# Recurrent mixer layer with short convolution, memory attention and gated feed-forward

A Trainium2 kernel in Tile, and a series of changes to it. Each change is traced through the code, then its result is given.

The kernel runs five phases over 2048 prompt tokens and 64 sample tokens: input projections with a short convolution, a chunked recurrent mixer, attention over 256 memory slots, the feed-forward up-projection, and the down-projection. Large products split each fp32 operand into a high and a low F32R part and accumulate several PE products in PSUM; ScalarE and VectorE make most of the splits, softmax and norms (GpSimd takes the power in `rstd`), SP issues loads and GpSimd most stores. `phase3` walks 16 chunks of 128 tokens with generators (`score`, `yout`, `sums`) stepped by hand; each normalised chunk waits in `todo` until `x2_T` transposes it into `x2T`. `phase4` runs 3 passes of 22 units on a block scheme of half-size operands (`T1` to `T4`, `B11`, `B21`, `B22`), in pools on the bytes that `phase3` gave up. Dependency tracking orders the engines, pool slots bound the overlap, and `manual_schedule` keeps the listed engines in code order.

## The inputs

The reference program's inputs, by name, type and shape:

~~~text
x_prompt: float32 [1, 2048, 1024]
x_sample: float32 [1, 64, 1024]
mem_prompt: float32 [1, 256, 1024]
cache_mem_k: float32 [1, 1, 256, 4, 256]
cache_mem_v: float32 [1, 1, 256, 4, 256]
state_conv: float32 [1, 1, 2, 512]
state_mlstm_C: float32 [1, 1, 4, 128, 128]
state_mlstm_n: float32 [1, 1, 4, 128]
state_mlstm_m: float32 [1, 1, 4]
state_ffn_conv: float32 [1, 1, 2, 5632]
norm_mix_pre: float32 [1, 1024]
w_in: float32 [1, 1024, 3592]
b_gates: float32 [1, 8]
conv_w: float32 [1, 3, 512]
mlstm_norm_w: float32 [1, 512]
w_out: float32 [1, 1024, 1024]
norm_mix_post: float32 [1, 1024]
norm_mem_pre: float32 [1, 1024]
norm_mem_kv: float32 [1, 1024]
w_mq: float32 [1, 1024, 1024]
w_mk: float32 [1, 1024, 1024]
w_mv: float32 [1, 1024, 1024]
w_mo: float32 [1, 1024, 1024]
norm_mem_post: float32 [1, 1024]
norm_ffn_pre: float32 [1, 1024]
w_up: float32 [1, 1024, 5632]
ffn_conv_w: float32 [1, 3, 5632]
w_down: float32 [1, 2816, 1024]
norm_ffn_post: float32 [1, 1024]
~~~

## The kernel

This version passes the check below. Parts that the changes do not touch are left out, as marked.

~~~python
from contextlib import ExitStack
import concourse.bass as bass
import concourse.tile as tile
from concourse import mybir
from concourse.masks import make_identity
F32 = mybir.dt.float32
F32R = mybir.dt.float32r
AF = mybir.ActivationFunctionType
ALU = mybir.AluOpType
AX = mybir.AxisListType
PSUM = bass.MemoryType.PSUM
P = 128
D = 1024
KT = 8
NP_TOK = 2048
NS_TOK = 64
T = NP_TOK + NS_TOK
NT = 17
H = 4
HD = 128
NR = NT * H
NF = 22
NM = 256
EPS = 1e-6
KSC = 128.0 ** -0.5
VW = HD + 1
KVO = H * VW + 512 + 512
THIRDS = [[(0, 384), (384, 384)], [(768, 384), (1152, 256)], [(1408, 384), (1792, 320)]]
GROUPS = [(0, 392), (392, 384), (776, 384), (1160, 384)]
NB = 352
NPASS = T // (2 * NB)
PARTS = [3, 3, 4, 4, 4, 4]
CG = dict(mix=0, mem=8, kv=16, ffn=24, mnw=32, cw=36, fw=48)
CST_W = 48 + 132
def tw(j):
    return P if j < 16 else NS_TOK
class Aligned:
    def __init__(self, pool):
        self.pool = pool
    def tile(self, shape, dtype, **kw):
        n = 1
        for d in shape[1:]:
            n *= d
        m = -(-n // 16) * 16
        if m == n:
            return self.pool.tile(list(shape), dtype, **kw)
        t = self.pool.tile([shape[0], m], dtype, **kw)[:, :n]
        if len(shape) == 3:
            return t.rearrange("p (a b) -> p a b", b=shape[2])
        if len(shape) == 4:
            return t.rearrange("p (a b c) -> p a b c", b=shape[2], c=shape[3])
        return t
class Prog:
    def __init__(self, tc, a, o):
        self.tc, self.nc, self.a, self.o = tc, tc.nc, a, o
    def dma(self, out, in_):
        self.nc.sync.dma_start(out=out, in_=in_)
    def store(self, out, in_):
        self.nc.gpsimd.dma_start(out=out, in_=in_)
    def pool(self, es, name, bufs=1, side=None, space=None):
        kw = dict(name=name, bufs=bufs, reuse_waits="tile")
        if side:
            kw["side"] = side
        if space is not None:
            kw["space"] = space
        pool = es.enter_context(self.tc.tile_pool(**kw))
        return pool if space is not None else Aligned(pool)
    def raw(self, src, shape=(P, D)):
        t = self.rawp.tile(list(shape), F32, tag="raw", name="raw", bufs=3)
        self.dma(t, src)
        return t
    def rstd(self, pool, ss, n, rows=P, tag="rs"):
        nc = self.nc
        v = pool.tile([P, 8], F32, tag=tag + "v", name=tag + "v", bufs=2)
        nc.vector.tensor_scalar(out=v[:rows, :n], in0=ss, scalar1=1.0 / D, scalar2=EPS, op0=ALU.mult, op1=ALU.add)
        r = pool.tile([P, 8], F32, tag=tag + "r", name=tag + "r", bufs=2)
        nc.gpsimd.tensor_tensor(out=r[:rows, :n], in0=v[:rows, :n], in1=self.mhalf[:rows, :n], op=ALU.pow)
        return r
    def split(self, hi, lo, src, eng=None):
        nc = self.nc
        nc.scalar.copy(hi, src)
        (eng or nc.vector).tensor_tensor(out=lo, in0=src, in1=hi.bitcast(F32), op=ALU.subtract)
    def split_g(self, hi, lo, src, g):
        nc = self.nc
        nc.scalar.activation(hi, src, AF.Copy, scale=g)
        nc.vector.scalar_tensor_tensor(out=lo, in0=src, scalar=g, in1=hi.bitcast(F32), op0=ALU.mult, op1=ALU.subtract)
# ... lines 87 to 93 left out
    def mm2(self, out, pairs, first=True, last=True):
        nc = self.nc
        n = len(pairs)
        for i, (l2, rh, rl) in enumerate(pairs):
            l2 = l2.rearrange("p two t -> p (two t)")
            nc.tensor.matmul(out, lhsT=l2, rhs=rh, start=(first and i == 0), stop=False)
            nc.tensor.matmul(out, lhsT=l2, rhs=rl, start=False, stop=(last and i == n - 1))
    def fold(self, dst, src):
        nc = self.nc
        nc.scalar.copy(dst, src[NS_TOK:P])
        nc.vector.tensor_tensor(out=dst, in0=src[0:NS_TOK], in1=dst, op=ALU.add)
    def build(self):
        tc, nc = self.tc, self.nc
        with ExitStack() as es:
            cp = self.pool(es, "const")
            self.pool(es, "edge", side="right").pool.tile([P, 8], F32, name="edge")
            self.rawp = self.pool(es, "raw", side="right")
            self.ident = cp.tile([P, P], F32, name="ident")
            make_identity(nc, self.ident)
            self.ones = cp.tile([P, P], F32, name="ones")
            nc.vector.memset(self.ones, 1.0)
            sm = cp.tile([P, 16 + 2 * NT], F32, name="small")
# ... lines 116 to 118 left out
            self.cst = cp.tile([P, CST_W], F32, name="cst")
            self.dma(self.cst, self.a["cst"])
            self.dma(self.bg, self.a["bg"].partition_broadcast(P))
            self.G = cp.tile([P, NT, 8], F32, name="G")
            self.aT = cp.tile([P, NR], F32, name="aT")
            self.em = cp.tile([P, NR], F32, name="em")
            self.wsb = cp.tile([P, NR], F32, name="wsb")
            self.wcb = cp.tile([P, NR], F32, name="wcb")
# ... lines 127 to 151 left out
    def phase1(self):
        tc, nc, a = self.tc, self.nc, self.a
        cst = self.cst
        with ExitStack() as es:
# ... lines 156 to 165 left out
            def load_w(i, parts=1):
                wh = wa.tile([P, KT, P], F32R, tag="wh", name="wh", bufs=3)
                wl = wa.tile([P, KT, P], F32R, tag="wl", name="wl", bufs=3)
# ... lines 169 to 174 left out
            def load_wb(g):
                c0, n = GROUPS[g]
                res = []
                for k in range(KT):
                    raw = wb.tile([P, 392], F32, tag="braw", name="braw", bufs=4)
                    self.dma(raw[:, :n], a["wB%d" % g][k])
                    bh = wb.tile([P, 392], F32R, tag="bh", name="bh", bufs=12)
                    bl = wb.tile([P, 392], F32R, tag="bl", name="bl", bufs=12)
# ... lines 183 to 185 left out
            xsm = st.tile([P, KT, 2, NS_TOK], F32R, name="xsm")
            class Chunk:
                pass
            def load_chunk(t0, n):
                ch = Chunk()
                ch.t0, ch.n, ch.r, ch.js = t0, n, None, None
                if (t0, n) in (THIRDS[0][0], THIRDS[1][1]):
                    ch.xs = xs = xq.tile([P, 2, KT, 384], F32R, tag="xs", name="xs", bufs=1)
                else:
                    ch.xs = xs = xp.tile([P, 2, KT, 384], F32R, tag="xs", name="xs", bufs=2)
                for k in range(KT):
                    raw = st.tile([P, 384], F32, tag="xraw", name="xraw", bufs=6)
# ... lines 198 to 203 left out
            def load_r(ch):
                t0, n = ch.t0, ch.n
                js = range(t0 // P, (t0 + n + P - 1) // P)
                ss = ev.tile([P, 4], F32, tag="ss", name="ss", bufs=2)
                if js[-1] == 16:
                    nc.vector.memset(ss, 0.0)
                for j in js:
                    w = tw(j)
                    xt = st.tile([P, D], F32, tag="xt", name="xt", bufs=2)
# ... lines 213 to 215 left out
            def need_r(ch):
# ... lines 217 to 225 left out
                pr = pa.tile([P, 512], F32, tag="aux", name="pr")
                for j in js:
                    w = tw(j)
                    dg = ev.tile([P, P], F32, tag="dg", name="dg", bufs=2)
# ... lines 230 to 232 left out
                ch.r = ev.tile([P, 384], F32, tag="rb", name="rb", bufs=3)
                nc.scalar.copy(ch.r[:, :n], pr[:, :n])
                ch.r2 = ev.tile([P, 384], F32, tag="r2", name="r2", bufs=3)
                nc.scalar.activation(ch.r2[:, :n], pr[:, :n], AF.Square)
            uh = ev.tile([P, 4, 2], F32, name="uh")
            us = ev.tile([P, 4, 2], F32, name="us")
            nc.vector.memset(uh, 0.0)
            self.dma(us, a["sconv"])
            def mmA(w, ch):
                n = ch.n
                pt = ps.tile([P, 512], F32, tag="mm", name="mm")
                self.mm3(pt[:, :n], [(w[0][:, k], w[1][:, k], ch.xs[:, 0, k, :n], ch.xs[:, 1, k, :n]) for k in range(KT)])
                need_r(ch)
                return pt
            def conv(i, chs, ws=None):
                cw = [cst[:, CG["cw"] + i * 3 + j:CG["cw"] + i * 3 + j + 1] for j in range(3)]
                def do_x(w, ch):
                    n = ch.n
                    pt = mmA(w, ch)
                    ch.t1 = t1 = ev.tile([P, 384], F32, tag="t1", name="t1", bufs=2)
                    nc.vector.tensor_tensor(out=t1[:, :n], in0=pt[:, :n], in1=ch.r2[:, :n], op=ALU.mult)
                def do_g(w, ch):
# ... lines 255 to 258 left out
                    u = ev.tile([P, 384 + 4], F32, tag="u", name="u", bufs=2)
# ... lines 260 to 271 left out
                    c = ev.tile([P, 384 + 2], F32, tag="c", name="c", bufs=3)
# ... lines 273 to 280 left out
                def do_b(w, ch):
                    t0, n = ch.t0, ch.n
                    pt = mmA(w, ch)
                    ya = ev.tile([P, 384], F32, tag="ya", name="ya", bufs=2)
# ... lines 285 to 302 left out
            def qproj(i, chs):
                w = load_w(12 + i)
                for ch in chs:
                    t0, n = ch.t0, ch.n
                    pt = mmA(w, ch)
                    qt = ev.tile([P, 384], F32, tag="ya", name="qt", bufs=2)
                    nc.vector.tensor_tensor(out=qt[:, :n], in0=pt[:, :n], in1=ch.r[:, :n], op=ALU.mult)
                    self.store(self.qT[i, :, t0:t0 + n], qt[:, :n])
            def modeB(g, wbs, chs):
                gn = GROUPS[g][1]
                for ch in chs:
                    t0, n, xs = ch.t0, ch.n, ch.xs
                    for s in range(0, n, P):
                        j = (t0 + s) // P
                        w = tw(j)
                        pt = ps.tile([P, 512], F32, tag="mm", name="mmb")
# ... lines 319 to 325 left out
                        if w < P:
                            ft = ev.tile([P, 392], F32, tag="eb", name="ft", bufs=3)
                            self.fold(ft[:w, :gn], pt[:, :gn])
                            pt = ft
                        eb = ev.tile([P, 392], F32, tag="eb", name="eb", bufs=3)
# ... lines 331 to 354 left out
            def mode_b(order, chs):
                nonlocal wbs
                for g in order:
                    if wbs is None or wbs[0] != g:
                        wbs = (g, load_wb(g))
                    modeB(g, wbs[1], chs)
# ... lines 361 to 398 left out
    def gates(self, ev, pa):
        tc, nc, a = self.tc, self.nc, self.a
        G = self.G
        V = nc.vector
# ... lines 403 to 405 left out
        def tl(nm, shape=(P, NT, 4)):
            return ev.tile(list(shape), F32, name=nm)
# ... lines 408 to 429 left out
        pt = pa.tile([P, 512], F32, tag="aux", name="pg")
# ... lines 431 to 442 left out
        pt2 = pa.tile([P, 512], F32, tag="aux", name="pg2")
# ... lines 444 to 468 left out
        pt3 = pa.tile([P, 512], F32, tag="aux", name="pg3")
# ... lines 470 to 476 left out
        pt4 = pa.tile([P, 512], F32, tag="aux", name="pg4")
# ... lines 478 to 482 left out
        pt5 = pa.tile([P, 512], F32, tag="aux", name="pg5")
# ... lines 484 to 487 left out
    def bcast(self, pool, key, name):
        t = pool.tile([P, D], F32, name=name)
        self.dma(t, self.a[key].partition_broadcast(P))
        return t
    def post(self, pool, halves, gb, xt, dst, w=P, tag="po", yn=None, junk=None, pg=False, hold=None):
        nc = self.nc
        ss = pool.tile([P, 2], F32, tag=tag + "ss", name=tag + "ss", bufs=2)
        cut = [slice(i * 512, (i + 1) * 512) for i in range(2)]
        for i, h in enumerate(halves):
            nc.scalar.activation(junk[:w] if junk is not None else yn[:w, cut[i]], h, AF.Square, accum_out=ss[:w, i:i + 1])
        for f in hold or ():
            f()
        for i, h in enumerate(halves):
            (nc.gpsimd if pg else nc.vector).tensor_tensor(out=yn[:w, cut[i]], in0=h, in1=gb[:w, cut[i]], op=ALU.mult)
        nc.vector.tensor_tensor(out=ss[:w, 0:1], in0=ss[:w, 0:1], in1=ss[:w, 1:2], op=ALU.add)
        r = self.rstd(pool, ss[:w, 0:1], 1, rows=w, tag=tag)
        def finish():
            for sl in cut:
                nc.vector.scalar_tensor_tensor(out=yn[:w, sl], in0=yn[:w, sl], scalar=r[:w, 0:1], in1=xt[:w, sl],
                                               op0=ALU.mult, op1=ALU.add)
                if hold is not None:
                    self.dma(dst[:, sl], yn[:w, sl])
            if hold is None:
                self.store(dst, yn[:w])
        if hold is None:
            finish()
        return finish
    def open_wo(self):
        self.wo_es = ExitStack()
        wp = self.wop = self.pool(self.wo_es, "wop", side="right")
        w = wp.tile([P, 7, D], F32R, tag="w", name="wo0")
        w7 = wp.tile([P, D], F32R, tag="w7", name="wo07")
# ... lines 520 to 523 left out
    def open_mem(self):
# ... lines 525 to 527 left out
        self.memx = mp.tile([P, 2, KT, NM], F32R, name="memx")
        ss = mp.tile([P, 2], F32, name="ssm")
# ... lines 530 to 539 left out
    def mem_norm(self, pa):
        nc, mp, r = self.nc, self.mp, self.rmem
        self.rbm = mp.tile([P, NM], F32, name="rbm")
        pr = pa.tile([P, 512], F32, tag="aux", name="prm")
        for j in range(2):
            dg = mp.tile([P, P], F32, tag="dgm", name="dgm", bufs=1)
# ... lines 546 to 548 left out
    def stream(self, pool, src, bufs=2, shape=(P, D), eng=None):
        raw = self.raw(src, shape)
        hi = pool.tile(list(shape), F32R, tag="hi", name="hi", bufs=bufs)
        lo = pool.tile(list(shape), F32R, tag="lo", name="lo", bufs=bufs)
        self.split(hi, lo, raw, eng)
        return hi, lo
    def mem_pieces(self, ps, py_):
        nc, a, mp = self.nc, self.a, self.mp
        n = 2
        for wname, oname, keep in (("wk", "mk", self.mkd), ("wv", "mv", self.mvd)):
            for ct in range(KT):
                hi, lo = self.mw.pop(0)
                i = n - 2
                pt = py_.tile([P, 512], F32, tag="yo", name="pmk") if i in (1, 3) else ps.tile([P, 512], F32, tag="fl", name="pmk")
                self.mm3(pt[:, :NM], [(hi[:, k], lo[:, k], self.memx[:, 0, k], self.memx[:, 1, k]) for k in range(KT)])
                mf = mp.tile([P, NM], F32, tag="mf", name="mf", bufs=2)
# ... lines 565 to 571 left out
    def sample_pieces(self, sm, ps):
        nc, a = self.nc, self.a
        V = nc.vector
        W = NS_TOK
        SC = 1.0 / 16.0
        xt = sm.tile([P, D], F32, tag="big", name="xs1", bufs=2)
        self.dma(xt[:W], self.x1[NP_TOK:T])
        ss = sm.tile([P, 1], F32, name="sss")
        xn = sm.tile([P, D], F32, tag="big", name="xns", bufs=2)
# ... lines 581 to 584 left out
        def ahead():
            nh, kp = todo.pop(0)
            return self.stream(sm, a["wq%d" % nh][2 * kp:2 * kp + 2].rearrange("k p c -> p k c"), shape=(P, 2, 512))
        ws = [ahead(), ahead()]
        yield
        ptx = ps.tile([P, KT, W], F32, tag="fl", name="ptx")
        for k in range(KT):
            nc.tensor.transpose(ptx[:, k], xn[:W, k * P:(k + 1) * P], self.ident[:W, :W])
        xs = sm.tile([P, KT, 2, W], F32R, name="xss")
        xg = sm.tile([P, KT, W], F32, tag="tT", name="xgs", bufs=2)
# ... lines 595 to 598 left out
        qs = sm.tile([P, D], F32, tag="big", name="qs", bufs=2)
        for nh in range(2):
            sl = slice(nh * 512, (nh + 1) * 512)
            pq = ps.tile([P, 512], F32, tag="fl", name="pq")
# ... lines 603 to 611 left out
        ptq = ps.tile([P, KT, W], F32, tag="fl", name="ptq")
        for k in range(KT):
            nc.tensor.transpose(ptq[:, k], qs[:W, k * P:(k + 1) * P], self.ident[:W, :W])
        qTs = sm.tile([P, KT, W], F32, tag="tT", name="qTs", bufs=2)
        V.tensor_copy(qTs, ptq)
        yield
        mx = sm.tile([P, 3, H], F32, name="mxs")
        pp = sm.tile([P, H, NM], F32, tag="big", name="pps", bufs=2)
        for hp in range(2):
            ck = self.raw(a["ckT"][4 * hp:4 * hp + 4].rearrange("k p m -> p k m"), (P, 4, NM))
            sc = ps.tile([P, 2, NM], F32, tag="fl", name="scs")
# ... lines 623 to 636 left out
        ptp = ps.tile([P, KT, W], F32, tag="fl", name="ptp")
        for k in range(KT):
            nc.tensor.transpose(ptp[:, k], pp[:W, k // 2, (k % 2) * P:(k % 2 + 1) * P], self.ident[:W, :W])
        pT = sm.tile([P, KT, W], F32, tag="tT", name="pTs", bufs=2)
# ... lines 641 to 643 left out
        pto = ps.tile([P, KT, W], F32, tag="fl", name="pto")
# ... lines 645 to 648 left out
        ot = sm.tile([P, KT, W], F32, tag="tT", name="ots", bufs=2)
        V.tensor_copy(ot, pto)
        self.store(self.od[:], ot)
        yield
    def phase2(self):
        tc, nc, a = self.tc, self.nc, self.a
        V = nc.vector
        with ExitStack() as es:
            es.callback(self.fl_es.close)
            es.enter_context(tc.manual_schedule(engines={self.pe}))
            ld = self.pool(es, "p2l")
            wp = self.pool(es, "p2w")
            wk = self.pool(es, "p2k")
            l2 = self.pool(es, "p2m")
            fl = self.fl
# ... lines 664 to 666 left out
            ld.tile([P, 16], F32, name="padl")
            wk.tile([P, 16], F32, name="padw")
            yns = [wp.tile([P, D], F32, name="yn2%d" % i) for i in range(2)]
            gb = wp.tile([P, D], F32, name="gb2")
            xt_ = wp.tile([P, D], F32, name="xt2")
            wo1 = wp.tile([P, 2, 4, D], F32R, name="wo1")
            wo = lambda part, k, sl: (self.wo0(part, k) if k < 4 else wo1[:, part, k - 4])[:, sl]
            cn = {16: wp.tile([P, H, VW], F32, name="cn_s"), 0: wp.tile([P, H, VW], F32, name="cn_p")}
            def load_wo(k):
                raw = self.raw(a["w_out"][k])
                self.split_g(wo1[:, 0, k - 4], wo1[:, 1, k - 4], raw, self.cst[:, CG["mnw"] + k - 4:CG["mnw"] + k - 3])
            class Ch:
                pass
            def a0(c):
                s = Ch()
                s.c, s.w = c, tw(c)
                w, t0 = s.w, c * P
                kvo = ld.tile([P, KVO], F32, tag="kvo", name="kvo_t", bufs=3)
                s.qT = qT = ld.tile([P, H, P], F32, tag="qT", name="qT_t", bufs=2)
                s.dt = nmb = wk.tile([P, H, P], F32, tag="nmb", name="nmb", bufs=2)
                s.q1 = wb = wk.tile([P, H, P], F32, tag="wb", name="wb", bufs=2)
                yat = l2.tile([P, H, P], F32, tag="yat", name="yat", bufs=1)
                ys = l2.tile([P, 2, KT, P], F32R, tag="ys", name="ys", bufs=3)
# ... lines 690 to 708 left out
                pk = ps.tile([P, H, P], F32, tag="sq", name="pk")
                for h in range(H):
                    nc.tensor.transpose(pk[:, h], kk[:, h], self.ident)
                s.kT = wk.tile([P, H, P], F32, tag="kT", name="kT", bufs=1)
# ... lines 713 to 718 left out
                s.kw = wk.tile([P, H, HD], F32, tag="kw", name="kw", bufs=1)
# ... lines 720 to 722 left out
            def a1(s):
                st = ps.tile([P, H, P], F32, tag="sq", name="st")
                for h in range(H):
                    nc.tensor.matmul(st[:, h], lhsT=s.kT[:, h], rhs=s.qT[:, h], start=True, stop=True)
                s.s1 = s.dt
                V.tensor_tensor(out=s.s1, in0=st, in1=s.dt, op=ALU.mult)
            def a2(s):
                c, s1 = s.c, s.s1
                ns = wk.tile([P, H, VW], F32, tag="ns", name="ns", bufs=1)
                sm = wk.tile([P, 6, H], F32, tag="sm", name="sm", bufs=2)
                s.yb = yb = wk.tile([P, H, HD], F32, tag="yb", name="yb", bufs=2)
                cur = cn[c if c == 16 else 0]
                for hp in range(2):
                    num = pn.tile([P, 2, VW], F32, tag="nd", name="num")
# ... lines 737 to 745 left out
                for hp in range(2):
                    dc = pn.tile([P, 2, VW], F32, tag="nd", name="dc")
# ... lines 748 to 770 left out
            def tr(s):
                py = ps.tile([P, H, P], F32, tag="sq", name="py")
                for h in range(H):
                    nc.tensor.transpose(py[:, h], s.yb[:, h], self.ident)
                self.split(s.yh[:, 4:8], s.yl[:, 4:8], py[:, :, :s.w])
            def b(s):
# ... lines 777 to 782 left out
                for q in range(2):
                    ks = range(4 * q, 4 * q + 4)
                    for nh in range(2):
                        sl = slice(nh * 512, (nh + 1) * 512)
                        if q == 0:
                            yo.append(py_.tile([P, 512], F32, tag="yo", name="yo"))
# ... lines 789 to 852 left out
    def open_ab(self):
        self.sp = self.pool(self.em_es, "absp", side="right")
        self.abn = 0
        self.mk = self.sp.tile([P, 2, KT, NM], F32R, tag="mkv", name="mk")
# ... lines 857 to 880 left out
    def phase3(self):
        tc, nc, a = self.tc, self.nc, self.a
        V = nc.vector
        SC = 1.0 / 16.0
        W = NS_TOK
        ap = self.pool(self.zes, "za").tile([P, 2, KT, D], F32R, name="A")
        bp = self.pool(self.zes, "zb").tile([P, 2, KT, D], F32R, name="B")
        A = lambda part, k, sl: ap[:, part, k, sl]
        B = lambda part, k, sl: bp[:, part, k, sl]
        with ExitStack() as es:
            es.enter_context(tc.manual_schedule(engines={self.pe}))
            py_ = self.pool(es, "p3py", bufs=3, space=PSUM)
            with ExitStack() as es0:
                zw = self.wop.tile([P, 7168], F32R, tag="w", name="zw")
                raw4 = self.wop.tile([P, D], F32, tag="w7", name="raw4")
# ... lines 896 to 907 left out
                def ahead():
                    n = next(todo, None)
                    if n:
                        ws.append(self.ab_stream(*n))
                for h in range(H):
                    hs = slice(h * NM, (h + 1) * NM)
                    for half in range(2):
                        wh, wl = ws.pop(0)
                        for q in range(4):
                            ki = 4 * half + q
                            cs = slice(q * P, (q + 1) * P)
                            pt = (py_ if q % 2 else ps).tile([P, 512], F32, tag="yo" if q % 2 else "mm", name="pA")
# ... lines 920 to 932 left out
                py = [pl.tile([P, 512], F32, tag="pq%d" % i, name="pys%d" % i) for i in range(2)]
                ysb = raw4
                for h in range(H):
                    for nh in range(2):
                        sl = slice(nh * 512, (nh + 1) * 512)
                        wh, wl = ws.pop(0)
                        for mt in range(2):
                            ms = slice(mt * P, (mt + 1) * P)
                            pt = (py_ if mt else ps).tile([P, 512], F32, tag="yo" if mt else "mm", name="pB")
# ... lines 942 to 953 left out
            es.enter_context(tc.manual_schedule(engines={mybir.EngineType.SP}))
            zq = self.zq = self.pool(self.qes, "zq", side="right")
            zq.tile([P, 32], F32, name="padq")
            wx = self.pool(es, "p3x", side="right")
            wk = self.pool(es, "p3k", side="right")
            p1_ = self.pool(es, "p3p1", bufs=2, space=PSUM)
            pt_ = self.pool(es, "p3pt", bufs=3, space=PSUM)
            class Ch:
                pass
            def halves_T(src, t):
                for q in range(2):
                    tp = pt_.tile([P, 4, P], F32, tag="tp", name="tp")
                    for k in range(4):
                        kk = 4 * q + k
                        nc.tensor.transpose(tp[:, k], src[:, kk * P:(kk + 1) * P], self.ident)
                    self.split(t[:, 0, 4 * q:4 * q + 4], t[:, 1, 4 * q:4 * q + 4], tp)
                return t
            def xT(c):
                s = Ch()
                s.c = c
                if c == 0:
                    s.x = self.raw(self.x1[0:P])
                s.ph = wk.tile([P, 2, KT, P], F32R, tag="ps3", name="ps3", bufs=2)
                if c == 0:
                    self.gb3 = self.bcast(wk, "g_mempost", "gb3")
                    self.yn3 = wk.tile([P, D], F32, name="yn3")
                    wk.tile([P, 32], F32, name="padk")
                s.pp = wk.tile([P, H, NM], F32, tag="pp", name="pp", bufs=2)
                t = wx.tile([P, 2, KT, P], F32R, tag="xs3", name="xs3", bufs=2)
                if c:
                    s.x = wx.tile([P, D], F32, tag="x1", name="x1t", bufs=1)
                    self.dma(s.x, self.x1[c * P:(c + 1) * P])
                s.xs = halves_T(s.x, t)
                return s
            def score(s):
                ss = wk.tile([P, 1], F32, tag="ss", name="ss3", bufs=2)
                pp = s.pp
                nc.scalar.activation(pp.rearrange("p h m -> p (h m)"), s.x, AF.Square, accum_out=ss)
                r = self.rstd(wk, ss, 1)
                sm = wk.tile([P, 4, H], F32, tag="sm", name="sm3", bufs=2)
                V.tensor_scalar_mul(sm[:, 3, 0:1], r[:, 0:1], SC)
                for nh in range(2):
                    sl = slice(nh * 512, (nh + 1) * 512)
                    hs = slice(2 * nh, 2 * nh + 2)
                    sc = p1_.tile([P, 2, NM], F32, tag="sc", name="sc3")
                    self.mm3(sc.rearrange("p h m -> p (h m)"),
                             [(s.xs[:, 0, k], s.xs[:, 1, k], A(0, k, sl), A(1, k, sl)) for k in range(KT)])
                    V.reduce_max(sm[:, 0, hs], sc, axis=AX.X)
                    V.tensor_scalar(out=sm[:, 1, hs], in0=sm[:, 0, hs], scalar1=sm[:, 3, 0:1], scalar2=-1.0,
                                    op0=ALU.mult, op1=ALU.mult)
                    for i in range(2):
                        h = 2 * nh + i
                        nc.scalar.activation(pp[:, h], sc[:, i], AF.Exp, bias=sm[:, 1, h:h + 1], scale=sm[:, 3, 0:1],
                                             accum_out=sm[:, 2, h:h + 1])
                    V.reciprocal(sm[:, 2, hs], sm[:, 2, hs])
                    V.tensor_tensor(out=pp[:, hs], in0=pp[:, hs], in1=sm[:, 2, hs].unsqueeze(2).broadcast_to([P, 2, NM]),
                                    op=ALU.mult)
                    yield
            def pT(s):
                halves_T(s.pp.rearrange("p h m -> p (h m)"), s.ph)
            def x2n(x2, xn, w=P):
                ss = zq.tile([P, 1], F32, tag="ss2", name="ss2", bufs=2)
                nc.scalar.activation(xn[:w], x2[:w], AF.Square, accum_out=ss[:w])
                r = self.rstd(zq, ss[:w], 1, rows=w, tag="r2")
                V.tensor_scalar_mul(xn[:w], x2[:w], r[:w, 0:1])
            def sums():
                KH = KT // 2
                for f in range(NF):
                    for q in range(2):
                        t = self.rawp.tile([P, 4, 2 * P], F32, tag="raw", name="sums", bufs=3)
                        for i, j in ((0, f), (1, NF + f)):
                            src = a["w_up"][j].rearrange("p (two k) c -> p two k c", two=2)[:, :, 2 * q:2 * q + 2]
                            for h in range(2):
                                self.dma(t[:, i + 2 * h], src[:, h].rearrange("p k c -> p (k c)"))
                        a11, a21, a12, a22 = (t[:, i] for i in range(4))
                        V.tensor_tensor(out=a22, in0=a21, in1=a22, op=ALU.add)
                        V.tensor_tensor(out=a21, in0=a11, in1=a21, op=ALU.subtract)
                        V.tensor_tensor(out=a11, in0=a22, in1=a11, op=ALU.subtract)
                        V.tensor_tensor(out=a12, in0=a12, in1=a11, op=ALU.subtract)
                        self.store(self.wsd[f, :, :, q * 2 * P:(q + 1) * 2 * P], t)
                        yield
            def yout(s):
                yos = []
                if s.c < 15:
                    xr = zq.tile([P, D], F32, tag="xr", name="xr", bufs=1)
                    self.dma(xr, self.x1[s.c * P:(s.c + 1) * P])
                for nh in range(2):
                    sl = slice(nh * 512, (nh + 1) * 512)
                    yo = py_.tile([P, 512], F32, tag="yo", name="yo3")
                    for q in range(2):
                        self.mm3(yo, [(s.ph[:, 0, k], s.ph[:, 1, k], B(0, k, sl), B(1, k, sl))
                                      for k in range(4 * q, 4 * q + 4)], first=(q == 0), last=(q == 1))
                        if q == 0:
                            yield
                    yos.append(yo)
                    if nh == 1:
                        self.post(wk, yos, self.gb3, xr if s.c < 15 else s.x, self.x2[s.c * P:(s.c + 1) * P], yn=self.yn3,
                                  junk=s.pp[:, 0:2].rearrange("p h m -> p (h m)"))
                        if s.c == 15:
                            xr = zq.tile([P, D], F32, tag="xr", name="xr", bufs=1)
                        x2n(self.yn3, xr)
                        todo.append((xr, s.c * P, P))
                    yield
            todo = self.x2todo = []
            ws = sums()
            def put_x2(n):
                for _ in range(min(n, len(todo))):
                    self.x2_T(pt_, "tp", *todo.pop(0))
            ch = {0: xT(0)}
            g = score(ch[0])
            next(g)
            ch[1] = xT(1)
            next(g)
            for i in range(16):
                g = score(ch[i + 1]) if i + 1 < 16 else iter(())
                next(g, None)
                if i == 0:
                    pT(ch[0])
                if i != 1:
                    next(ws, None)
                next(g, None)
                if i < 15:
                    put_x2(1)
                if i + 2 < 16:
                    ch[i + 2] = xT(i + 2)
                if i > 2:
                    next(ws, None)
                y = yout(ch[i])
                next(y)
                next(ws, None)
                next(y)
                if i < 15:
                    put_x2(1)
                if i + 1 < 16:
                    pT(ch[i + 1])
                next(y)
                if i > 1:
                    next(ws, None)
                put_x2(1)
                next(y)
                if i == 1:
                    xt = self.rawp.tile([P, D], F32, tag="raw", name="xs1b", bufs=3)
                    yt = self.rawp.tile([P, D], F32, tag="raw", name="ysb2", bufs=3)
                    self.dma(xt[:W], self.x1[NP_TOK:T])
                    self.dma(yt[:W], self.ys[:])
                    self.post(wk, [yt[:W, 0:512], yt[:W, 512:D]], self.gb3, xt, self.x2[NP_TOK:T], w=W, yn=yt,
                              junk=ch[1].pp[:, 0:2].rearrange("p h m -> p (h m)"))
                    x2n(yt, xt, W)
                    todo.append((xt, NP_TOK, W))
            assert next(ws, 0) == 0
    def x2_T(self, pp, tag, xn, t0, w):
        nc = self.nc
        xg = self.zq.tile([P, KT, P], F32, tag="xg", name="xg", bufs=1)
        for q in range(2):
            tp = pp.tile([P, 4, P], F32, tag=tag, name="tp2")
            for k in range(4):
                kk = 4 * q + k
                nc.tensor.transpose(tp[:, k, :w], xn[:w, kk * P:(kk + 1) * P], self.ident[:w, :w])
            g = self.cst[:, CG["ffn"] + 4 * q:CG["ffn"] + 4 * q + 4].unsqueeze(2).broadcast_to([P, 4, w])
            nc.vector.tensor_tensor(out=xg[:, 4 * q:4 * q + 4, :w], in0=tp[:, :, :w], in1=g, op=ALU.mult)
        self.store(self.x2T[:, :, t0:t0 + w].rearrange("k p t -> p k t"), xg[:, :, :w])
    def phase4(self):
        tc, nc, a = self.tc, self.nc, self.a
        V = nc.vector
        cst = self.cst
        KH = KT // 2
        self.zes.close()
        self.zes = ExitStack()
        with ExitStack() as es:
            es.enter_context(tc.manual_schedule(engines={self.pe, mybir.EngineType.SP}))
# ... lines 1124 to 1128 left out
            def t_op(n):
                pool = right if n in ("T3", "B21") else left
                return pool.tile([P, KH, 2, NB], F32R, tag=n, name=n, bufs=1)
            def t_raw(n):
                return left.tile([P, KH, NB], F32, tag=n, name=n, bufs=1)
            def w_op(n, bufs=1):
                return left.tile([P, 2, 2, KH, P], F32R, tag=n, name=n, bufs=bufs)
            ops = {n: t_op(n) for n in ("B11", "T2")}
            raws = {n: t_raw(n) for n in ("R11", "R12", "R21", "R22")}
            first = {n: w_op(n) for n in ("wa", "wb")}
            X = early.tile([P, KH, NB], F32, tag="X", name="X", bufs=1)
            halo = right.tile([P, 2 * NF, 2], F32, name="halo")
            halos = right.tile([P, 2 * NF, 2], F32, name="halos")
            nc.gpsimd.memset(halo, 0.0)
            class W:
                pass
            units = [(p, f) for p in range(NPASS) for f in range(NF)]
            def w_load(u):
                if u >= len(units):
                    return None
                w = W()
                w.u = u
                f = units[u][1]
                w.r = {}
                w.r["wa"] = self.raw(a["w_up"][f], (P, KT, P)).rearrange("p (two k) c -> p two k c", two=2)
                for n, i in (("wb", 0), ("wc", 2)):
                    w.r[n] = early.tile([P, 2, KH, P], F32, tag="ws", name="ws", bufs=3)
                    self.dma(w.r[n].rearrange("p i k c -> p i (k c)"), self.wsd[f, :, i:i + 2])
                w.r["wd"] = right.tile([P, KH, P], F32, tag="wr1", name="wr1", bufs=2)
                self.dma(w.r["wd"], a["w_up"][NF + f][:, KH:KT])
                w.o = {}
                return w
            def w_split(w, n):
                if w is None:
                    return
                if n == "wd":
                    o = left.tile([P, 2, KH, P], F32R, tag="wd", name="wd", bufs=1)
                else:
                    o = first.pop(n, None)
                    if o is None:
                        o = w_op(n, 2 if n == "wc" else 1)
                self.split(o[:, 0], o[:, 1], w.r[n])
                w.o[n] = o
            class Tk:
                pass
            def t_load(p):
                t = Tk()
                t0 = 2 * NB * p
                t.r = raws if p == 0 else {n: t_raw(n) for n in ("R11", "R12", "R21", "R22")}
                t.w = None
                for n in ("R11", "R21", "R12", "R22"):
                    k0, c0 = (int(n[1]) - 1) * KH, t0 + (int(n[2]) - 1) * NB
                    self.dma(t.r[n], self.x2T[k0:k0 + KH, :, c0:c0 + NB].rearrange("k p t -> p k t"))
                    if p == 0 and t.w is None:
                        t.w = w_load(0)
                t.o = {}
                t.X = X if p == 0 else None
                return t
            def t_split(p, t, n, src):
                o = ops[n] if p == 0 and n in ops else t_op(n)
                self.split(o[:, :, 0], o[:, :, 1], src)
                t.o[n] = o
            def t_adds(t):
                V.tensor_tensor(out=t.r["R12"], in0=t.r["R12"], in1=t.r["R11"], op=ALU.subtract)
                if t.X is None:
                    t.X = early.tile([P, KH, NB], F32, tag="X", name="X", bufs=1)
                V.tensor_tensor(out=t.X, in0=t.r["R22"], in1=t.r["R12"], op=ALU.subtract)
            def t_t3(t):
                V.tensor_tensor(out=t.r["R11"], in0=t.X, in1=t.r["R11"], op=ALU.subtract)
            def t_t4(t):
                V.tensor_tensor(out=t.r["R21"], in0=t.r["R21"], in1=t.X, op=ALU.subtract)
            def prod(pt, w, n, i, o, more=False):
                h, l = (w.o[n][:, j] if i is None else w.o[n][:, j, i] for j in range(2))
                self.mm3(pt[:, :NB], [(h[:, k], l[:, k], o[:, k, 0], o[:, k, 1]) for k in range(KH)],
                         first=not more, more=more)
            def ptile():
                return pu.tile([P, 512], F32, tag="up", name="up")
            def vt(n, bufs=1):
                return left.tile([P, NB], F32, tag=n, name=n, bufs=bufs)
            def cbuf(j, p, n, bufs):
                c = left.tile([P, 2 * NB + 4], F32, tag=n, name=n, bufs=bufs)
                nc.scalar.copy(c[:, 0:2], halo[:, j])
                if p == NPASS - 1:
                    nc.scalar.copy(c[:, NPL + 2:NPL + 4], halos[:, j])
                return c
            NPL = NP_TOK - 2 * NB * (NPASS - 1)
            def put(c, p, half, f):
                if half == 0:
                    f(c[:, 2:NB + 2], slice(0, NB))
                elif p < NPASS - 1:
                    f(c[:, NB + 2:2 * NB + 2], slice(0, NB))
                else:
                    m = NPL - NB
                    f(c[:, NB + 2:NPL + 2], slice(0, m))
                    f(c[:, NPL + 4:2 * NB + 4], slice(m, NB))
            def conv(j, p, c, n, bufs):
                w = [cst[:, CG["fw"] + j * 3 + i:CG["fw"] + j * 3 + i + 1] for i in range(3)]
                e = 2 * NB + (2 if p == NPASS - 1 else 0)
                d = left.tile([P, 2 * NB + 4], F32, tag=n, name=n, bufs=bufs)
# ... lines 1228 to 1233 left out
                else:
                    nc.scalar.copy(halo[:, j], c[:, NPL:NPL + 2])
                    nc.scalar.copy(halos[:, j], c[:, 2 * NB + 2:2 * NB + 4])
                return d, e
            class Un:
                pass
            def head1(u, w, o):
                v = Un()
# ... lines 1242 to 1247 left out
            def head2(v, o):
                pb = ptile()
                prod(pb, v.w, "wa", 1, o["B21"])
                v.ca = cbuf(v.f, v.p, "ca", 2)
                put(v.ca, v.p, 0, lambda d, sl: V.tensor_tensor(out=d, in0=pb[:, sl], in1=v.p1[:, sl], op=ALU.add))
            tk = t_load(0)
            w = tk.w
            w_split(w, "wa")
            t_split(0, tk, "B11", tk.r["R11"])
            t_split(0, tk, "B21", tk.r["R21"])
            v = head1(0, w, tk.o)
            t_adds(tk)
            t_split(0, tk, "T2", tk.X)
            w_split(w, "wb")
            head2(v, tk.o)
            t_split(0, tk, "T1", tk.r["R12"])
            w_split(w, "wc")
            t_t3(tk)
            t_split(0, tk, "T3", tk.r["R11"])
            t_t4(tk)
            ws = {1: w_load(1)}
            w_split(ws[1], "wa")
            t_split(0, tk, "T4", tk.r["R21"])
            w_split(w, "wd")
            t_split(0, tk, "B22", tk.r["R22"])
            nt = None
            for u, (p, f) in enumerate(units):
                w, n = v.w, ws.pop(u + 1, None)
                ws[u + 2] = w_load(u + 2)
                o = tk.o
                last = f == NF - 1 and p + 1 < NPASS
                if f == 3 and p + 1 < NPASS:
                    nt = t_load(p + 1)
                if f == NF - 2 and p + 1 < NPASS:
                    t_adds(nt)
                prod(v.a, w, "wb", 0, o["T2"], more=True)
# ... lines 1284 to 1301 left out
                if last:
                    t_split(p + 1, nt, "T3", nt.r["R11"])
                    t_t4(nt)
                on = nt.o if last else o
# ... lines 1306 to 1311 left out
                if last:
                    t_split(p + 1, nt, "T4", nt.r["R21"])
                if n:
                    head2(vn, on)
# ... lines 1316 to 1318 left out
                if last:
                    t_split(p + 1, nt, "B22", nt.r["R22"])
                    tk = nt
                da, e = conv(f, p, v.ca, "da", 2)
                V.tensor_tensor(out=da[:, :e], in0=da[:, :e], in1=dg[:, :e], op=ALU.mult)
                t0 = 2 * NB * p
                if p < NPASS - 1:
                    self.store(self.hd[f, :, t0:t0 + e], da[:, :e])
                else:
                    self.store(self.hd[f, :, t0:NP_TOK], da[:, :NPL])
                    self.store(self.hd[f, :, NP_TOK:T], da[:, NPL + 2:e])
                if u == 1:
                    self.dma(halos, a["sffn"])
                    while self.x2todo:
                        self.x2_T(tpp, "tp", *self.x2todo.pop(0))
                v = vn
            for i, t in enumerate((halo, halos)):
                self.store(self.o["ffc"][i], t.rearrange("p j t -> p (j t)"))
        self.qes.close()
    def phase5(self):
        tc, nc, a = self.tc, self.nc, self.a
        V = nc.vector
        with ExitStack() as es:
            es.enter_context(tc.manual_schedule(engines={self.pe}))
            ac0 = self.pool(es, "p5a")
            w0 = self.pool(es, "p5w")
            ac1 = self.pool(es, "p5b")
            ld = self.pool(es, "p5l", side="right")
            w1 = self.pool(es, "p5v", side="right")
            ev = self.pool(es, "p5e", side="right")
            py = self.pool(es, "p5y", bufs=8, space=PSUM)
            acc = [(ac0 if j < 6 else ac1).tile([P, D], F32, name="acc%d" % j) for j in range(NT)]
            gpost = ev.tile([P, D], F32, name="gpost")
            junk = ev.tile([P, 512], F32, name="junk5")
            def load_down(pi, f0, nf):
                ws = []
                pool = w1 if pi % 2 else w0
                for i in range(nf):
                    raw = self.raw(a["w_down"][f0 + i])
                    wh = pool.tile([P, D], F32R, tag="h%d" % i, name="dh", bufs=1)
                    wl = pool.tile([P, D], F32R, tag="l%d" % i, name="dl", bufs=1)
# ... lines 1360 to 1362 left out
            def load_h(f0, nf, t0):
                n = min(2 * P, T - t0)
                hr = ld.tile([P, 4, 2 * P], F32, tag="hr", name="hr", bufs=2)
                self.dma(hr[:, :nf, :n], self.hd[f0:f0 + nf, :, t0:t0 + n].rearrange("f p t -> p f t"))
                hh = ld.tile([P, 2, 4, 2 * P], F32R, tag="hh", name="hh", bufs=2)
# ... lines 1368 to 1377 left out
            def need(i):
                if i < len(work) and i not in hs:
                    pi, t0 = work[i]
                    hs[i] = load_h(f0s[pi], PARTS[pi], t0)
# ... lines 1382 to 1385 left out
            for i, (pi, t0) in enumerate(work):
# ... lines 1387 to 1397 left out
                for j in range(t0 // P, (t0 + min(2 * P, T - t0) + P - 1) // P):
                    w = tw(j)
                    s = j * P - t0
                    if last:
                        xt = ld.tile([P, D], F32, tag="xt", name="xt5", bufs=2)
                        self.dma(xt[:w], self.x2[j * P:j * P + w])
                    for nh in range(2):
                        sl = slice(nh * 512, (nh + 1) * 512)
                        pt = py.tile([P, 512], F32, tag="y", name="y5")
# ... lines 1407 to 1415 left out
                    if last:
                        yv = acc[j]
                        if w < P:
                            fo = ev.tile([P, D], F32, name="fo5")
# ... lines 1420 to 1428 left out
_OUTS = dict(y=(T, D), mk=(KT, P, NM), mv=(KT, P, NM), conv=(P, 4, 2, 2), cn=(P, 2, H, VW), m=(1, 8), ffc=(2, P, 4 * NF))
def layout(i):
# ... lines 1431 to 1433 left out
    A = dict(x=x, xT=c(x.T).reshape(KT, P, T))
    w = i["w_in"][0]
    xc, gb, gc, q, k, v, o, g = np.split(w, [512, 1024, 1536, 2048, 2560, 3072, 3584], axis=1)
    def ct(m):
        n = m.shape[1] // P
        return m.reshape(KT, P, n, P).transpose(2, 1, 0, 3)
# ... lines 1440 to 1449 left out
    def cols(m):
        return c(m.reshape(-1, P).T)
    def taps(m):
        return c(m.reshape(3, -1, P).transpose(2, 1, 0).reshape(P, -1))
# ... lines 1454 to 1477 left out
def unlayout(r):
# ... lines 1479 to 1483 left out
    C = [c(r["cn"][:, s, :, :HD].transpose(1, 0, 2)).reshape(1, 1, H, HD, HD) for s in range(2)]
# ... lines 1485 to 1489 left out
def kernel(**inputs):
# ... lines 1491 to 1495 left out
    a = {k: nc.dram_tensor("in_" + k, v.shape, mybir.dt.from_np(v.dtype), kind="ExternalInput").ap()
         for k, v in arrays.items()}
    o = {k: nc.dram_tensor("out_" + k, s, F32, kind="ExternalOutput").ap() for k, s in _OUTS.items()}
# ... lines 1499 to 1503 left out
~~~

## The check

Each version is built for the chip and then run in the instruction-level simulator with its race detector on. The run must end, and the outputs must be finite and agree with the reference within bounds. A version can fail by a data race (a PSUM bank conflict among them), a semaphore race, a deadlock, NaN or inf, wrong values, a read of memory that it has not written, or a refusal by the build. The simulator fills memory that was never written with NaN and refuses most reads of bytes that still belong to an earlier tile. Tile gives a tile its slot at its first write; tiles of one tag take their slots in the order in which the code first writes them, while other ready work may be reordered; a deadlock over slots is found when the kernel is built.

## Change 1, to the kernel above

~~~diff
--- before.py
+++ after.py
@@ -1089,7 +1089,6 @@
                 next(y)
                 if i > 1:
                     next(ws, None)
-                put_x2(1)
                 next(y)
                 if i == 1:
                     xt = self.rawp.tile([P, D], F32, tag="raw", name="xs1b", bufs=3)
@@ -1100,7 +1099,8 @@
                               junk=ch[1].pp[:, 0:2].rearrange("p h m -> p (h m)"))
                     x2n(yt, xt, W)
                     todo.append((xt, NP_TOK, W))
-            assert next(ws, 0) == 0
+            for _ in ws:
+                pass
     def x2_T(self, pp, tag, xn, t0, w):
         nc = self.nc
         xg = self.zq.tile([P, KT, P], F32, tag="xg", name="xg", bufs=1)
~~~

The change removes the `put_x2(1)` call before the last `next(y)` of each iteration, and replaces the closing assert on `ws` with a loop that drains it. Two things are to be checked: whether chunk 14's `xr` has its `x2_T` reads placed so that chunk 15's `xr` can take the single slot, and whether `sums` stores all its pieces to `self.wsd` exactly once.

`xr` has one slot (`bufs=1`). Chunk 13 is popped in iteration 14, whose `yout` then appends chunk 14. In iteration 15 both remaining `put_x2(1)` calls sit under `if i < 15`, so chunk 14's transposes come only in `phase4`, at `if u == 1`. Chunk 15's `xr` is first written by the `AF.Square` activation in `x2n`, which needs that slot.

`manual_schedule` keeps the PE in code order, so those transposes stand behind unit 0's products. Beyond `zq`, `early` (17,920 bytes) and `right` (27,392) lie over the closed `p3x` (20,480) and most of `p3k` (33,792). `yn3` falls under `right`, where all but 768 bytes hold product operands or the raw weights that one is split from, and chunk 15's `x2n` has yet to read it. So `x2n` waits for the slot, the slot for the transposes, they for the products, the products for operands on `yn3`'s bytes, and those bytes for `x2n`.

`sums` has 22 × 2 = 44 pieces against 15 + 13 + 16 + 14 = 58 calls. Each is stored once; the closing loop finds none.

Verdict: it deadlocks.

Result: the version deadlocked.

~~~text
DeadlockException: Deadlock detected!
Tile xr_13638 (needed by I-13640, InstActivation from kernel.py::1016) is waiting for a slot of tag 'xr' (without tag= or offset=, a tile's tag is its name) of pool 'zq' (bufs=1); all of that tag's slots are held by xr_13489.
If the tiles on a line above must be live at the same time, raise bufs= for their tag or give some of them another tag.
  line 1499, in kernel: with tile.TileContext(nc) as tc:
~~~

## Change 2, to the kernel above

~~~diff
--- before.py
+++ after.py
@@ -951,9 +951,7 @@
                 self.dma(self.ys[:], ysb[:W])
             self.em_es.close()
             self.wo_es.close()
-            es.enter_context(tc.manual_schedule(engines={mybir.EngineType.SP}))
             zq = self.zq = self.pool(self.qes, "zq", side="right")
-            zq.tile([P, 32], F32, name="padq")
             wx = self.pool(es, "p3x", side="right")
             wk = self.pool(es, "p3k", side="right")
             p1_ = self.pool(es, "p3p1", bufs=2, space=PSUM)
@@ -977,7 +975,6 @@
                 if c == 0:
                     self.gb3 = self.bcast(wk, "g_mempost", "gb3")
                     self.yn3 = wk.tile([P, D], F32, name="yn3")
-                    wk.tile([P, 32], F32, name="padk")
                 s.pp = wk.tile([P, H, NM], F32, tag="pp", name="pp", bufs=2)
                 t = wx.tile([P, 2, KT, P], F32R, tag="xs3", name="xs3", bufs=2)
                 if c:
@@ -1037,6 +1034,8 @@
                 if s.c < 15:
                     xr = zq.tile([P, D], F32, tag="xr", name="xr", bufs=1)
                     self.dma(xr, self.x1[s.c * P:(s.c + 1) * P])
+                else:
+                    xr = s.x
                 for nh in range(2):
                     sl = slice(nh * 512, (nh + 1) * 512)
                     yo = py_.tile([P, 512], F32, tag="yo", name="yo3")
@@ -1047,10 +1046,8 @@
                             yield
                     yos.append(yo)
                     if nh == 1:
-                        self.post(wk, yos, self.gb3, xr if s.c < 15 else s.x, self.x2[s.c * P:(s.c + 1) * P], yn=self.yn3,
+                        self.post(wk, yos, self.gb3, xr, self.x2[s.c * P:(s.c + 1) * P], yn=self.yn3,
                                   junk=s.pp[:, 0:2].rearrange("p h m -> p (h m)"))
-                        if s.c == 15:
-                            xr = zq.tile([P, D], F32, tag="xr", name="xr", bufs=1)
                         x2n(self.yn3, xr)
                         todo.append((xr, s.c * P, P))
                     yield
@@ -1328,12 +1325,11 @@
                     self.store(self.hd[f, :, t0:NP_TOK], da[:, :NPL])
                     self.store(self.hd[f, :, NP_TOK:T], da[:, NPL + 2:e])
                 if u == 1:
-                    self.dma(halos, a["sffn"])
                     while self.x2todo:
                         self.x2_T(tpp, "tp", *self.x2todo.pop(0))
                 v = vn
             for i, t in enumerate((halo, halos)):
-                self.store(self.o["ffc"][i], t.rearrange("p j t -> p (j t)"))
+                self.dma(self.o["ffc"][i], t.rearrange("p j t -> p (j t)"))
         self.qes.close()
     def phase5(self):
         tc, nc, a = self.tc, self.nc, self.a
~~~

The change drops phase3's SP manual schedule and two pads, uses `s.x` as chunk 15's `xr`, deletes the `halos` load, and stores `ffc` through `self.dma`. Two things are to be checked: whether `halos` is written before `cbuf` reads it on the last pass, and whether chunk 15's `s.x`, from pool `p3x`, still owns its bytes when phase4's `x2_T` reads it.

`nc.gpsimd.memset(halo, 0.0)` clears `halo` alone, and the deleted DMA was what brought `a["sffn"]` into `halos`. On the last pass `cbuf` copies `halos[:, j]` before `conv` writes that column, so the read meets unwritten bytes. That fault shows only when the program runs, and the build comes first.

Chunk 15's `s.x` is the `x1` tile of `p3x`, a pool that closes with `phase3`. `x2n` now writes it, and `todo` keeps it for the transposes at `if u == 1`. `early` lies on `p3x`'s bytes beside `zq`: `x1` is at 16,384 to 20,480 of its pool, the third `ws` slot at 13,824 to 17,920. Each is last in its pool, so they share bytes from either edge.

Unit 1's `wb` is a `ws` tile of `early`, so its load likely waits for `s.x`. At `u == 1`, `prod(v.a, w, "wb", 0, o["T2"], more=True)` needs the load and precedes the transposes on a PE held in code order. Load, product and transposes wait in a circle.

Verdict: it deadlocks.

Result: the version deadlocked.

~~~text
DeadlockException: Deadlock detected!
  line 1495, in kernel: with tile.TileContext(nc) as tc:
~~~

## Change 3, to the kernel above

~~~diff
--- before.py
+++ after.py
@@ -1037,6 +1037,8 @@
                 if s.c < 15:
                     xr = zq.tile([P, D], F32, tag="xr", name="xr", bufs=1)
                     self.dma(xr, self.x1[s.c * P:(s.c + 1) * P])
+                else:
+                    xr = s.x
                 for nh in range(2):
                     sl = slice(nh * 512, (nh + 1) * 512)
                     yo = py_.tile([P, 512], F32, tag="yo", name="yo3")
@@ -1047,10 +1049,8 @@
                             yield
                     yos.append(yo)
                     if nh == 1:
-                        self.post(wk, yos, self.gb3, xr if s.c < 15 else s.x, self.x2[s.c * P:(s.c + 1) * P], yn=self.yn3,
+                        self.post(wk, yos, self.gb3, xr, self.x2[s.c * P:(s.c + 1) * P], yn=self.yn3,
                                   junk=s.pp[:, 0:2].rearrange("p h m -> p (h m)"))
-                        if s.c == 15:
-                            xr = zq.tile([P, D], F32, tag="xr", name="xr", bufs=1)
                         x2n(self.yn3, xr)
                         todo.append((xr, s.c * P, P))
                     yield
~~~

The change makes `yout` use `s.x` as `xr` for chunk 15, in place of a new tile from `zq`, so `x2n` writes its result into `s.x`. Two things are to be checked: whether `s.x`, from pool `p3x`, still owns its bytes when phase4's `x2_T` reads it, and whether `x2n` overwrites `s.x` only after `post` has read the residual.

For chunk 15, `s.x` is `wx.tile([P, D], F32, tag="x1", name="x1t", bufs=1)`, and `wx` closes when `phase3` leaves `es`. `todo` now carries that tile into `phase4`, where `x2_T` reads it at `if u == 1`. The pool `early` is opened on the bytes that `p3x` held beside `zq`. Two `xs3` tiles put `x1` at 16,384 to 20,480 of `p3x`; `X` and two `ws` tiles put the third `ws` slot at 13,824 to 17,920 of `early`. Each is last in its pool, so they overlap counted from either edge.

Unit 1's `wb` is a `ws` tile of `early`, so its DMA likely waits until `s.x` is released. Release needs the transposes. The PE is in code order and reaches them only after `prod(v.a, w, "wb", 0, o["T2"], more=True)` of unit 1, which needs that DMA. The circle is closed when the kernel is built.

The second place is in order: `finish` in `post` reads `xt` before `x2n` overwrites it, and dependency tracking keeps that order.

Verdict: it deadlocks.

Result: the version deadlocked.

~~~text
DeadlockException: Deadlock detected!
  line 1499, in kernel: with tile.TileContext(nc) as tc:
~~~

## Change 4, to the kernel above

~~~diff
--- before.py
+++ after.py
@@ -664,8 +664,6 @@
             ps = self.pool(es, "p2ps", bufs=2, space=PSUM)
             pn = self.pool(es, "p2pn", bufs=2, space=PSUM)
             py_ = self.pool(es, "p2py", bufs=3, space=PSUM)
-            ld.tile([P, 16], F32, name="padl")
-            wk.tile([P, 16], F32, name="padw")
             yns = [wp.tile([P, D], F32, name="yn2%d" % i) for i in range(2)]
             gb = wp.tile([P, D], F32, name="gb2")
             xt_ = wp.tile([P, D], F32, name="xt2")
@@ -951,9 +949,7 @@
                 self.dma(self.ys[:], ysb[:W])
             self.em_es.close()
             self.wo_es.close()
-            es.enter_context(tc.manual_schedule(engines={mybir.EngineType.SP}))
             zq = self.zq = self.pool(self.qes, "zq", side="right")
-            zq.tile([P, 32], F32, name="padq")
             wx = self.pool(es, "p3x", side="right")
             wk = self.pool(es, "p3k", side="right")
             p1_ = self.pool(es, "p3p1", bufs=2, space=PSUM)
@@ -977,7 +973,6 @@
                 if c == 0:
                     self.gb3 = self.bcast(wk, "g_mempost", "gb3")
                     self.yn3 = wk.tile([P, D], F32, name="yn3")
-                    wk.tile([P, 32], F32, name="padk")
                 s.pp = wk.tile([P, H, NM], F32, tag="pp", name="pp", bufs=2)
                 t = wx.tile([P, 2, KT, P], F32R, tag="xs3", name="xs3", bufs=2)
                 if c:
@@ -1056,9 +1051,6 @@
                     yield
             todo = self.x2todo = []
             ws = sums()
-            def put_x2(n):
-                for _ in range(min(n, len(todo))):
-                    self.x2_T(pt_, "tp", *todo.pop(0))
             ch = {0: xT(0)}
             g = score(ch[0])
             next(g)
@@ -1072,24 +1064,21 @@
                 if i != 1:
                     next(ws, None)
                 next(g, None)
-                if i < 15:
-                    put_x2(1)
+                while todo and i < 15:
+                    self.x2_T(pt_, "tp", *todo.pop(0))
                 if i + 2 < 16:
                     ch[i + 2] = xT(i + 2)
-                if i > 2:
-                    next(ws, None)
                 y = yout(ch[i])
                 next(y)
                 next(ws, None)
                 next(y)
-                if i < 15:
-                    put_x2(1)
+                while todo:
+                    self.x2_T(pt_, "tp", *todo.pop(0))
                 if i + 1 < 16:
                     pT(ch[i + 1])
                 next(y)
                 if i > 1:
                     next(ws, None)
-                put_x2(1)
                 next(y)
                 if i == 1:
                     xt = self.rawp.tile([P, D], F32, tag="raw", name="xs1b", bufs=3)
@@ -1100,7 +1089,8 @@
                               junk=ch[1].pp[:, 0:2].rearrange("p h m -> p (h m)"))
                     x2n(yt, xt, W)
                     todo.append((xt, NP_TOK, W))
-            assert next(ws, 0) == 0
+            for _ in ws:
+                pass
     def x2_T(self, pp, tag, xn, t0, w):
         nc = self.nc
         xg = self.zq.tile([P, KT, P], F32, tag="xg", name="xg", bufs=1)
@@ -1120,7 +1110,7 @@
         self.zes.close()
         self.zes = ExitStack()
         with ExitStack() as es:
-            es.enter_context(tc.manual_schedule(engines={self.pe, mybir.EngineType.SP}))
+            es.enter_context(tc.manual_schedule(engines={self.pe}))
             left = self.pool(es, "p4l")
             early = self.pool(es, "p4e", side="right")
             right = self.pool(es, "p4r", side="right")
@@ -1175,12 +1165,9 @@
                 t = Tk()
                 t0 = 2 * NB * p
                 t.r = raws if p == 0 else {n: t_raw(n) for n in ("R11", "R12", "R21", "R22")}
-                t.w = None
-                for n in ("R11", "R21", "R12", "R22"):
+                for n in ("R11", "R12", "R22", "R21"):
                     k0, c0 = (int(n[1]) - 1) * KH, t0 + (int(n[2]) - 1) * NB
                     self.dma(t.r[n], self.x2T[k0:k0 + KH, :, c0:c0 + NB].rearrange("k p t -> p k t"))
-                    if p == 0 and t.w is None:
-                        t.w = w_load(0)
                 t.o = {}
                 t.X = X if p == 0 else None
                 return t
@@ -1251,7 +1238,7 @@
                 v.ca = cbuf(v.f, v.p, "ca", 2)
                 put(v.ca, v.p, 0, lambda d, sl: V.tensor_tensor(out=d, in0=pb[:, sl], in1=v.p1[:, sl], op=ALU.add))
             tk = t_load(0)
-            w = tk.w
+            w = w_load(0)
             w_split(w, "wa")
             t_split(0, tk, "B11", tk.r["R11"])
             t_split(0, tk, "B21", tk.r["R21"])
@@ -1333,7 +1320,7 @@
                         self.x2_T(tpp, "tp", *self.x2todo.pop(0))
                 v = vn
             for i, t in enumerate((halo, halos)):
-                self.store(self.o["ffc"][i], t.rearrange("p j t -> p (j t)"))
+                self.dma(self.o["ffc"][i], t.rearrange("p j t -> p (j t)"))
         self.qes.close()
     def phase5(self):
         tc, nc, a = self.tc, self.nc, self.a
~~~

The change removes four pads and the SP manual schedules of phase3 and phase4, drains `todo` with loops, steps `sums` less often, reorders phase4's first loads, and stores `ffc` through `self.dma`. Two things are to be checked: whether each `xr` is read by `x2_T` before the next takes its slot, and whether the reordered SP loads obtain their slots without a cycle.

Chunks 0 to 14 first write `xr`, one slot, in `yout`'s first step, and are appended in its fourth. For chunks 0 to 13, in the next iteration `while todo and i < 15` empties `todo` before `y = yout(ch[i])`, so chunk i's transposes precede chunk i + 1's load; the two entries of iteration 1 both leave in iteration 2. In iteration 15 the second loop pops chunk 14, and chunk 15's `xr` is first written in the last `next(y)`. Chunk 15 alone waits for `u == 1`, in `zq`, open until `self.qes.close()`.

`R11`, `R12`, `R22` and `R21` each have a tag of their own and read `x2T` columns 0 to 703, stored in `phase3` from chunks 0 to 5. Their bytes come from `A`, last read by chunk 15's `score`. `w_load(0)` takes one of three `raw` slots, returned by the stores of `sums` (45 calls for 44 pieces), two of three `ws` and one of two `wr1`. The `p3x` and `p3k` bytes are released by chunk 15's `post` and `x2n`, which need nothing from `phase4`. Each of these waits points backwards, and later units take slots that earlier units' splits return.

Verdict: it passes the check.

Result: the version passed the check.

## Change 5, to the kernel above

~~~diff
--- before.py
+++ after.py
@@ -1072,12 +1072,10 @@
                 if i != 1:
                     next(ws, None)
                 next(g, None)
-                if i < 15:
-                    put_x2(1)
+                while todo and i < 15:
+                    self.x2_T(pt_, "tp", *todo.pop(0))
                 if i + 2 < 16:
                     ch[i + 2] = xT(i + 2)
-                if i > 2:
-                    next(ws, None)
                 y = yout(ch[i])
                 next(y)
                 next(ws, None)
@@ -1120,7 +1118,7 @@
         self.zes.close()
         self.zes = ExitStack()
         with ExitStack() as es:
-            es.enter_context(tc.manual_schedule(engines={self.pe, mybir.EngineType.SP}))
+            es.enter_context(tc.manual_schedule(engines={self.pe}))
             left = self.pool(es, "p4l")
             early = self.pool(es, "p4e", side="right")
             right = self.pool(es, "p4r", side="right")
~~~

The change drains `todo` fully at the first transpose point, removes the `next(ws, None)` under `if i > 2`, and takes SP out of phase4's manual schedule. Two things are to be checked: whether the remaining calls exhaust `sums` before `assert next(ws, 0) == 0`, and whether phase4's loads, with SP order left to the scheduler, obtain their `raw`, `ws` and `R` slots without a cycle.

`sums` yields 22 × 2 = 44 times. The calls that remain are 15 under `if i != 1`, 16 after the first `next(y)` and 14 under `if i > 1`, 45 in all. The 44th makes the last store, the 45th finds the generator finished, and the assert's `next(ws, 0)` returns 0. Chunk 14 is still popped by the `put_x2(1)` ahead of iteration 15's last `next(y)`, so chunk 15's `xr` gets the slot inside `phase3`.

In `phase4`, `w_split(w, "wa")` and `w_split(ws[1], "wa")` return two of three `raw` slots before the loop; later, `head2(vn, on)` in iteration u needs unit u + 1's `wa` already split, so units u + 1 and u + 2 hold at most two. Unit 0's `wb` and `wc` are split before the loop. Unit 2's second `ws` tile can take the slot that the split of unit 1's `wc` returns, and that split waits for its own load. Pass 0's `R` tiles are last read by the adds and splits ahead of the loop, so `t_load(1)` at `f == 3` finds them free. No wait needs a later load.

Verdict: it passes the check.

Result: the version passed the check.

## Change 6, on top of change 4

~~~diff
--- before.py
+++ after.py
@@ -949,6 +949,7 @@
                 self.dma(self.ys[:], ysb[:W])
             self.em_es.close()
             self.wo_es.close()
+            es.enter_context(tc.manual_schedule(engines={mybir.EngineType.SP}))
             zq = self.zq = self.pool(self.qes, "zq", side="right")
             wx = self.pool(es, "p3x", side="right")
             wk = self.pool(es, "p3k", side="right")
@@ -1110,7 +1111,7 @@
         self.zes.close()
         self.zes = ExitStack()
         with ExitStack() as es:
-            es.enter_context(tc.manual_schedule(engines={self.pe}))
+            es.enter_context(tc.manual_schedule(engines={self.pe, mybir.EngineType.SP}))
             left = self.pool(es, "p4l")
             early = self.pool(es, "p4e", side="right")
             right = self.pool(es, "p4r", side="right")
~~~

The change puts SP under the manual schedule again in phase3 and phase4, so its DMAs issue in code order. Two things are to be checked: whether phase4's loads in the order `R11`, `R12`, `R22`, `R21`, `w_load(0)` each obtain their bytes without waiting on a later SP DMA, and whether phase3's `raw`, `x1` and `xr` loads do the same.

On SP, `phase4` starts with `R11`, `R12`, `R22`, `R21`. Their `left` bytes were `A`'s, last read by chunk 15's `score` products, and `x2T` columns 0 to 703 come from chunks 0 to 5; all of that precedes them in code. `w_load(0)` takes a `raw` slot that a stored `sums` piece returned, and `ws` and `wr1` bytes from `p3x` and `p3k`. Those end with chunk 15's `post` and `x2n`; the `xr` slot that `x2n` needs was emptied by `while todo` in iteration 15. None of these needs a later SP DMA.

In `phase3`, the `x1` load of chunk i + 2 follows the first step of `score(ch[i + 1])`, which holds the Square read, and that chunk's `halves_T`; only chunk 15's `s.x` is also read by `post`. The `xr` load of chunk i follows the loop that transposes chunk i − 1. `raw` has three slots: a `sums` piece ends with its own GpSimd store. `xs1b` keeps one slot until iteration 2's loop, and the piece stepped before that loop needs only one of the other two.

Verdict: it passes the check.

Result: the version passed the check.

## Change 7, on top of change 4

~~~diff
--- before.py
+++ after.py
@@ -949,6 +949,7 @@
                 self.dma(self.ys[:], ysb[:W])
             self.em_es.close()
             self.wo_es.close()
+            es.enter_context(tc.manual_schedule(engines={mybir.EngineType.SP}))
             zq = self.zq = self.pool(self.qes, "zq", side="right")
             wx = self.pool(es, "p3x", side="right")
             wk = self.pool(es, "p3k", side="right")
~~~

The change puts SP under the manual schedule in phase3 alone, so its DMAs there issue in code order while phase4 leaves SP to the scheduler. Two things are to be checked: whether each phase3 load into `raw`, `x1` and `xr` can get its slot without waiting on a later SP DMA, and whether phase4's first loads get their bytes once phase3's pools close.

In `phase3` the `x1` tag has one slot. Chunk i + 2 is loaded by `xT(i + 2)`, after chunk i + 1's `halves_T` and the Square activation in the first step of `score(ch[i + 1])`, its only readers below chunk 15. The one `xr` slot is emptied by `while todo and i < 15` before `yout` loads the next chunk. `raw` has three: each `sums` piece is released by its own adds and GpSimd store, and `xs1b` holds one slot from iteration 1 to the loop of iteration 2, with a single piece stepped in between. Each wait ends through PE, ACT, DVE or GpSimd work fed by SP loads already issued.

When `es` closes, `p3x` and `p3k` still owe chunk 15's `post` and `x2n`. `x2n` writes a new `xr`, whose slot iteration 15's second loop freed by transposing chunk 14, so both pools drain without `phase4`. `A` ends with chunk 15's `score`, which frees its bytes of `left` for `R11`, `R12`, `R22` and `R21`. `w_load(0)` then needs one `raw`, two `ws` and one `wr1` slot of three, three and two, and SP there may take any load that is ready.

Verdict: it passes the check.

Result: the version passed the check.
